# A change to a kernel

A Trainium2 kernel in raw Bass. Each change is traced through the code before it is run; then its result is given, and at the end why.

## The inputs

From the reference program:

~~~python
D_MODEL = 1024
BATCH = 1
SEQ = 1024
DEPTH = 1
DEC_BATCH = 8
DEC_SEQ = 1
PAST_LEN = 8192
PAGE_SIZE = 128
N_MEM = 256
CHUNK = 64
CONV_W = 4
EPS = 1e-6
GDN_HEADS = 8
GDN_DK = 128
GDN_DV = 128
GDN_QK = GDN_HEADS * GDN_DK
GDN_V = GDN_HEADS * GDN_DV
GDN_CONV_CH = 2 * GDN_QK + GDN_V
SSM_DINNER = 2 * D_MODEL
SSM_HEADDIM = 64
SSM_HEADS = SSM_DINNER // SSM_HEADDIM
SSM_GROUPS = 8
SSM_DSTATE = 128
SSM_BC = SSM_GROUPS * SSM_DSTATE
SSM_CONV_CH = SSM_DINNER + 2 * SSM_BC
X_HEADS = 4
X_HEADDIM = D_MODEL // X_HEADS
D_FF = 4 * D_MODEL
IN_SPLITS = (GDN_CONV_CH, GDN_V, GDN_HEADS, GDN_HEADS, SSM_DINNER, SSM_CONV_CH, SSM_HEADS, D_MODEL, D_MODEL)
IN_COLS = GDN_CONV_CH + GDN_V + 2 * GDN_HEADS + SSM_DINNER + SSM_CONV_CH + SSM_HEADS + 2 * D_MODEL
kernel_name = "hybrid_gdn_ssd_memxattn_step"
~~~

The reference program's inputs, by name, type and shape:

~~~text
x_prompt: float32 [1, 1024, 1024]
x_sample: float32 [8, 1, 1024]
mem_prompt: float32 [1, 256, 1024]
state_gdn_conv: float32 [1, 8, 3, 3072]
state_gdn: float32 [1, 8, 8, 128, 128]
state_ssm_conv: float32 [1, 8, 3, 4096]
state_ssm: float32 [1, 8, 32, 64, 128]
cache_mem_k: float32 [1, 8, 256, 4, 256]
cache_mem_v: float32 [1, 8, 256, 4, 256]
g_mix: float32 [1, 1024]
w_in: float32 [1, 1024, 12336]
gdn_conv_w: float32 [1, 4, 3072]
gdn_A_log: float32 [1, 8]
gdn_dt_bias: float32 [1, 8]
gdn_norm_w: float32 [1, 128]
w_gdn_up: float32 [1, 1024, 1024]
ssm_conv_w: float32 [1, 4, 4096]
ssm_conv_b: float32 [1, 4096]
ssm_dt_bias: float32 [1, 32]
ssm_A_log: float32 [1, 32]
ssm_D: float32 [1, 32]
ssm_norm_w: float32 [1, 2048]
w_ssm_up: float32 [1, 2048, 1024]
w_out: float32 [1, 1024, 1024]
g_mem: float32 [1, 1024]
w_mk: float32 [1, 1024, 1024]
w_mv: float32 [1, 1024, 1024]
g_x: float32 [1, 1024]
w_cq: float32 [1, 1024, 1024]
w_co: float32 [1, 1024, 1024]
g_ff: float32 [1, 1024]
w_ff_up: float32 [1, 1024, 4096]
w_ff_down: float32 [1, 4096, 1024]
g_final: float32 [1024]
~~~

## The kernel

This version passes the check below. Parts that the changes do not touch are left out, as marked.

~~~python
from contextlib import ExitStack
import concourse.bass as bass
from concourse import mybir
F32 = mybir.dt.float32
F32R = mybir.dt.float32r
ALU = mybir.AluOpType
ACT = mybir.ActivationFunctionType
AX_X = mybir.AxisListType.X
P = 128
def wait(eng, sem, value):
    if isinstance(value, int) and value <= 0:
        return
# ... lines 13 to 27 left out
    def before(self, name, it=0):
        b, n = self.place[name]
        return self.base[b] + it * self.per[b] + n
    def after(self, name, it=0):
# ... lines 32 to 53 left out
def hybrid_step(nc, io):
    x_prompt, x_sample, mem_prompt = io["x_prompt"], io["x_sample"], io["mem_prompt"]
    T, D = x_prompt.shape[1:]
    NB = x_sample.shape[0]
    NT = T + NB
    KT = D // P
    NC = T // P
# ... lines 61 to 68 left out
    SG_N = 8
    HPG = SH_N // SG_N
# ... lines 71 to 85 left out
    with ExitStack() as ctx:
        place = {}
        def sb(name, cols, rows=P):
# ... lines 89 to 103 left out
        ident = sb("ident", P)
        ones = sb("ones", P)
        triu = sb("triu", P)
        eps = sb("eps", 1)
# ... lines 108 to 137 left out
        cut = [0]
# ... lines 139 to 195 left out
        y8sq_ready, ysq_ready, yroot_ready, yrn_ready, ys_ready, bc8_ready = (
            sem(n) for n in ("y8sq_ready", "ysq_ready", "yroot_ready", "yrn_ready", "ys_ready", "bc8_ready"))
# ... lines 198 to 219 left out
        cut[0] = 0
# ... lines 221 to 243 left out
        cut[0] = XH_AT
# ... lines 245 to 247 left out
        cut[0] = 0
# ... lines 249 to 275 left out
        cut[0] = raw_at
# ... lines 277 to 283 left out
        cut[0] = 0
# ... lines 285 to 289 left out
        cut[0] = raw_at
# ... lines 291 to 293 left out
        cut[0] = 0
# ... lines 295 to 305 left out
        yo8 = [yt[:, 2 * T + q * NB:2 * T + (q + 1) * NB] for q in range(2)]
# ... lines 307 to 314 left out
        bc8 = table(2 * P)[0:NB, :]
        SST = [table(2 * P), gh[:, 0:2 * P]]
        shx, snw, ecs = table(2 * 17), table(2), table(NC * HPG)
        scw = table(4 * 29).rearrange("p (u r) -> p u r", u=4)
        ssq, srn = table(NC), table(NC)
        xdts, ysm, y8, sq8, r8, z8 = (table(2 * NB) for _ in range(6))
        assert tcut[0] <= (7 + NB) * P
        cut[0] = 0
# ... lines 323 to 343 left out
        M_N, XH_N = io["cache_mem_k"].shape[2], io["cache_mem_k"].shape[3]
# ... lines 345 to 347 left out
        cut[0] = KT * NT
# ... lines 349 to 381 left out
        wh, wl = ([wparts[:, (2 * part_ + i) * KT * P:(2 * part_ + i + 1) * KT * P] for i in range(2)]
                  for part_ in range(2))
# ... lines 384 to 391 left out
        cut[0] = KT * NT
# ... lines 393 to 413 left out
        names = ["rw", "tk0", "tk1", "s8", "tv0", "tv1",
                 "kk0", "kk1", "qk0", "qk1", "tq0", "tq1", "t8", "y0", "y1"]
# ... lines 416 to 427 left out
        names += [("od", 5), ("n8", 3), ("to0", 6), ("to1", 7)]
        gdn_plan = Banks(setup_plan.next_base(), names)
        FILL = {"rw": 8, "norm": 8, "turn": 8, "kkqk": 8, "scan": 4, "decode": 8, "level": 4}
        STEPS = ["rw", "norm", "turn", "kkqk"] + [f"level{L}" for L in range(1, 7)] \
            + [f"scan{c}" for c in range(NC)] + ["decode"]
        LAST_FILL = {"rw": 8, "norm": 6, "turn": 6, "kkqk": 4, "scan": 3, "decode": 0, "level": 0}
        def fills(step, table=FILL):
# ... lines 435 to 444 stand in the diff
        def sfills(step):
            n = lambda s: SFILL[s.rstrip("0123456789")]
            i = SSTEPS.index(step)
            return sum(n(s) for s in SSTEPS[:i]), sum(n(s) for s in SSTEPS[:i + 1])
        KV_N, MEM_T = 2 * KT, 2 * MT
        KFILL = {"cb": 12, "decode": 28, "norm": 16}
        KSTEPS = ["cb"] + [f"scan{c}" for c in range(NC)] + ["fs", "decode", "norm"]
# ... lines 452 to 454 left out
        assert kfills("norm")[1] == KV_N * KT
        mem_plan = Banks(ssm_plan.next_base(SG_N), ["xst", "xr8", "qt0", "qt1"])
# ... lines 457 to 477 left out
        W_KV = W_SSM + 6 * SG_N
# ... lines 479 to 483 left out
        A_KV = A_SSM + 18 * SG_N
# ... lines 485 to 499 left out
        SQ_F = SQ_SSM + 2 * SG_N
# ... lines 501 to 503 left out
        def cols(ap, c):
            return ap[:, c * P:(c + 1) * P]
        def half(ap, j):
            return ap[:, j * 512:(j + 1) * 512].rearrange("p (c i) -> p c i", c=4)
        def spread(col, n=P):
            return col.unsqueeze(2).broadcast_to([col.shape[0], col.shape[1], n])
        def per_chunk(mat, n):
            return mat.unsqueeze(1).broadcast_to([mat.shape[0], n, mat.shape[1]])
        SETUP_ENDS = 5
        @block.sync
        def _(sp):
# ... lines 515 to 524 left out
            for n, name in enumerate(["g_mix", "g_mem", "g_x", "g_ff"]):
# ... lines 526 to 576 left out
            def body(h, after):
                head_slab(h + 1, 1)
                wait(sp, sdec_stored, h * 16)
                sd_load(h)
                head_slab(h + 1, 2)
                wait(sp, qg_ready, h + 1)
                gb_load(h + 1)
                head_slab(h + 1, 3)
                if after:
                    head_slab(h + 2, 0)
# ... lines 587 to 641 left out
            def row_stores(g):
                sp.wait_ge(bank_taken[ssm_plan.bank("rw")], ssm_plan.after("rw", g))
# ... lines 644 to 650 left out
            def stores(g):
# ... lines 652 to 661 left out
                for q in range(2):
# ... lines 663 to 666 left out
                    sp.dma_start(tile[:, T:NT], yo8[q]).then_inc(yb_stored, 16)
# ... lines 668 to 686 left out
            def body(g, first, more, then):
                if not more:
                    sp.wait_ge(proj_full, 3 * W_KV)
                    sp.dma_start(memtok, mem_prompt[0].rearrange("(t p) c -> p t c", p=P)).then_inc(mem_loaded, 16)
                    kv_slab(1)
                row_stores(g)
                if not first:
                    stores(g - 1)
                if more:
                    ssm_slab(g + 1, 2)
                wait(sp, ssd_stored, 32 * g)
                ssd_load(g)
                if more:
                    ssm_slab(g + 1, 3)
                if not more:
                    kv_slab(2)
                csb_load(g, 3)
                if more:
                    ssm_slab(g + 1, 4)
                    ssm_slab(g + 1, 5)
                    csb_load(g + 1, 1)
                    csb_load(g + 1, 2)
                if then:
                    ssm_slab(g + 2, 0)
                elif more:
                    kv_slab(0)
                if more:
                    csb_load(g + 1, 0)
                if then:
                    ssm_slab(g + 2, 1)
# ... lines 717 to 727 left out
            sp.wait_ge(yb_stored, 64 * SG_N // 2)
# ... lines 729 to 742 left out
            sp.wait_ge(yb_stored, 64 * SG_N)
# ... lines 744 to 800 left out
            for q in range(FQ_N):
                part_ = slice(q * KT * P, (q + 1) * KT * P)
# ... lines 803 to 816 left out
        def _(pe):
            def hand(plan, name, it, mms):
                b = plan.bank(name)
                wait(pe, bank_taken[b], plan.before(name, it))
                for mm in mms(psum[:, b, :]):
                    last = mm
                last.then_inc(bank_full[b], 1)
            def taken(plan, name, it=0):
                pe.wait_ge(bank_taken[plan.bank(name)], plan.after(name, it))
# ... lines 826 to 931 left out
            def body(h, more):
                def fill(step, part=None):
                    a, z = fills(step, FILL if more else LAST_FILL)
                    if part is not None:
                        mid = (a + z) // 2
                        a, z = ((a, mid), (mid, z))[part]
                    if more:
                        qkvg(h + 1, a, z)
                    else:
                        gate_steps(a, z)
# ... lines 942 to 1080 left out
            def bcxz(g, m0, m1):
                project_parts(6 * g, W_SSM, m0, m1, lambda u, n: (proj_taken, 18 * g + (A_SSM + 3 * u + n - 2)),
                              6 * [(xh, xl)])
            bcxz(0, 24, 144)
            bT, xT0, xT1, cT = sconv
            def memory_rows():
                pe.wait_ge(memtok_scaled, MT)
                for m in range(MEM_T):
                    t, j, b = m // 2, m % 2, m % 3
                    wait(pe, memt_taken, m - 2)
                    for i in range(4):
                        mm = pe.transpose(psum[:, b, i * P:(i + 1) * P],
                                          memtok[:, t, (4 * j + i) * P:(4 * j + i + 1) * P], ident[:, :])
# ... lines 1094 to 1106 left out
            def memory_tokens():
                pe.wait_ge(proj_taken, A_UPB)
                for m in range(2 * MEM_T):
# ... lines 1110 to 1113 left out
                    for i in range(4):
                        at_k = (4 * j + i) * M_N + t * P
                        mm = pe.transpose(psum[:, m % 3, i * P:(i + 1) * P], src[:, at_k:at_k + P], ident[:, :])
# ... lines 1117 to 1141 left out
            def body(g, more):
                def fill(step):
                    if more:
                        bcxz(g + 1, *sfills(step))
                    elif step == "tx":
                        memory_rows()
                    elif step in KSTEPS:
                        keys_values(*kfills(step))
                pe.wait_ge(proj_taken, 18 * g + (A_SSM + 18))
                hand(G, "rw", g, lambda bk: (
                    pe.transpose(bk[0:11, u * P:(u + 1) * P], sraw[u][:, T:T + 11], ident[:, :]) for u in range(4)))
                fill("rw")
                pe.wait_ge(sx_ready, 4 * g + 1)
                for j in range(2):
                    hand(G, f"tb{j}", g, lambda bk, j=j: (
                        pe.transpose(cols(bk, i), cols(bT, 4 * j + i), ident[:, :]) for i in range(4)))
                fill("tb")
                pe.wait_ge(sx_ready, 4 * g + 3)
                for j in range(4):
                    hand(G, f"tx{j}", g, lambda bk, j=j: (
                        pe.transpose(cols(bk, i), cols(sconv[1 + i % 2], 2 * j + i // 2), ident[:, :])
                        for i in range(4)))
                fill("tx")
                pe.wait_ge(sx_ready, 4 * g + 4)
                hand(G, "t8", g, lambda bk: (
                    pe.transpose(bk[0:NB, i * P:(i + 1) * P], t[:, T:NT], ident[:, :]) for i, t in enumerate((bT, cT))))
# ... lines 1168 to 1171 left out
                fill("cb")
                taken(G, "tb1", g)
                taken(G, "tx3", g)
                for c in range(NC):
# ... lines 1176 to 1180 left out
                    def outputs(bk, c=c):
# ... lines 1182 to 1185 left out
                        if c:
                            taken(G, f"su{c - 1}", g)
                            yield pe.matmul(bk[:, 2 * P:4 * P], cols(cT, c), SST[c % 2], start=True, stop=True)
                    hand(G, f"y{c}", g, outputs)
                    if c == 1:
                        pe.wait_ge(z_ready, 2 * g + 2)
# ... lines 1192 to 1211 stand in the diff
                    for q in range(2)))
                if not more:
                    fill("norm")
                for p in range(4):
                    pe.wait_ge(ys_ready, NC * g + 2 * p + 2)
                    hand(G, f"to{p}", g, lambda bk, p=p: (
                        pe.transpose(cols(bk, i), yt[:, (2 * p + i % 2) * 2 * P + (i // 2) * P:][:, 0:P], ident[:, :])
                        for i in range(4)))
            body(0, True)
            with pe.Fori(1, SG_N - 1) as g:
                body(g, True)
            body(SG_N - 1, False)
# ... lines 1224 to 1228 left out
            for b in range(3, 6):
                pe.wait_ge(bank_taken[b], ssm_plan.next_base(SG_N)[b])
# ... lines 1231 to 1272 left out
            def project_all(base, before, hi, lo, ready=None, beside=()):
                for i in range(max(1, len(beside))):
                    project3(2 * i, base, lambda u, n: before(2 * i, u, n), hi, lo, ready if i == 0 else None)
                    if beside:
                        beside[i]()
                with pe.Fori(max(1, len(beside)), KT // 2) as pair:
# ... lines 1279 to 1283 left out
            project_all(W_CQ, lambda j, u, n: (sum_taken, V_CO - 2 + n) if isinstance(j, int) and j + u == 0 else
                        (proj_taken, 3 * j + (A_CQ + 3 * u + n - 2)), xBv, xlow0,
                        ready=lambda k: (xl_ready, k + 1), beside=(x_sums,))
# ... lines 1287 to 1289 left out
            for j in range(2):
                hand(G, f"qt{j}", 0, lambda bk, j=j: (
                    pe.transpose(bk[0:NB, i * P:(i + 1) * P], qT[:, (4 * j + i) * NT + T:(4 * j + i + 1) * NT],
                                 ident[:, :]) for i in range(4)))
# ... lines 1294 to 1307 left out
            for h, s in HALVES:
                pe.wait_ge(p_ready, 2 * h + s + 1)
                for t in range(MT):
                    hand(G, f"pt{t}_{h}{s}", 0, lambda bk, t=t, s=s: (
                        pe.transpose(cols(bk, c), pr[s][:, c, t * P:(t + 1) * P], ident[:, :]) for c in range(4)))
# ... lines 1313 to 1315 left out
                hand(G, f"st_{h}{s}", 0, lambda bk, s=s: (
                    pe.transpose(bk[0:XH_N, t * P:(t + 1) * P], s8[s][:, t, :], ident[:, :]) for t in range(MT)))
# ... lines 1318 to 1345 left out
            for q in range(FQ_N):
                base, v0, a0 = W_FU + 2 * KT * q, V_FU + V_Q * q, A_END + A_Q * q
                project_all(base, lambda j, u, n: (sum_taken, v0 - 2 + n) if isinstance(j, int) and j + u == 0 else
                            (proj_taken, 3 * j + (a0 + 3 * u + n - 2)), xFv, xlowv,
                            ready=(lambda k: (xl_ready, KT + k + 1)) if q == 0 else None,
                            beside=(ff_sums, ff_spread) if q == 0 else ())
# ... lines 1352 to 1361 left out
        def _(act):
# ... lines 1363 to 1366 left out
            def move(plan, name, it, dst, src, func=ACT.Copy, **kw):
                act.activation(dst, src(got(plan, name, it)), func, **kw).then_inc(bank_taken[plan.bank(name)], 1)
# ... lines 1369 to 1403 left out
            def roots_of(i):
# ... lines 1405 to 1408 left out
                if i == 2:
                    act.wait_ge(xs8_ready, 1)
                    root = act.activation(stat[0:NB, NC:NC + 1], stat[0:NB, NC:NC + 1], ACT.Sqrt, scale=1.0 / D,
                                          bias=eps[0:NB, :])
# ... lines 1413 to 1443 left out
            act.activation(rows72[64:72, :], raw72[64:72, :], ACT.Exp, scale=-1.0).then_inc(act_to_dve, 1)
# ... lines 1445 to 1479 left out
            def stores(h):
                act.wait_ge(bank_taken[G.bank("su7")], G.after("su7", h))
# ... lines 1482 to 1494 left out
            def gate_tile(pair, u, n):
                tg = (gbst if u % 2 else tgate)[u // 2]
                act.wait_ge(proj_full, 18 * pair + (3 * (W_UPA + u) + n + 1))
                act.activation(tg[:, n * GW:(n + 1) * GW], psum[:, n, 0:GW], ACT.Tanh, scale=0.5).then_inc(proj_taken, 1)
# ... lines 1499 to 1502 left out
            def body(h, first, more):
                def evac(step):
                    a, z = fills(step, FILL if more else LAST_FILL)
                    if more:
                        evacuate(h + 1, a // 8, z // 8)
                    else:
                        for m in range(a // 8, z // 8):
                            gate_tile(0, m // 3, m % 3)
# ... lines 1511 to 1514 left out
                act.wait_ge(bank_taken[G.bank("rw")], G.after("rw", h))
# ... lines 1516 to 1531 left out
                act.activation(kroot, krec, ACT.Sqrt).then_inc(kroot_ready, 1)
                act.wait_ge(dec_diff, h + 1)
                act.activation(dec1, dec1, ACT.Exp, scale=-1.0).then_inc(dec_exp, 1)
# ... lines 1535 to 1574 left out
                act.activation(oroot, osum, ACT.Sqrt).then_inc(oroot_ready, 1)
# ... lines 1576 to 1590 left out
            def gates(pair, first, last):
                def outputs_high(part_):
                    act.wait_ge(oa_stored, 16 * GH_N)
                    act.wait_ge(oa_loaded[part_], 16 * 4)
                    for k in range(4 * part_, 4 * part_ + 4):
                        act.activation(rounded(oah[:, k, :]), oraw[:, k, :], ACT.Copy).then_inc(oah_ready, 1)
                for u in range(2 if first else 0, 6):
                    for n in range(3):
# ... lines 1599 to 1607 left out
                        if first and (u, n) in ((2, 2), (3, 0)):
# ... lines 1609 to 1618 left out
            def evacuate(g, a, z):
                for m in range(a, z):
# ... lines 1621 to 1629 left out
                    else:
                        act.activation(zraw[u - 4][:, n * GW:(n + 1) * GW], psum[:, n, 0:GW], ACT.Copy, scale=0.5
                                       ).then_inc(proj_taken, 1)
            def stanh(g, u):
                if u < 4:
                    act.wait_ge(sconv_done, 4 * g + u + 1)
                    wait(act, stanh_used, 4 * g + u)
                    act.activation(stnh, sconv[u], ACT.Tanh).then_inc(stanh_ready, 1)
                else:
                    act.wait_ge(proj_taken, 18 * g + (A_SSM + 3 * u + 3))
                    if not (isinstance(g, int) and g == 0):
                        act.wait_ge(bank_full[G.bank("tz3")], G.after("tz3", g - 1))
                        act.wait_ge(yz_ready, 4 * g)
                    act.activation(zs[u - 4], zraw[u - 4], ACT.Tanh).then_inc(ztanh_ready, 1)
            for u in range(6):
# ... lines 1645 to 1647 left out
                if 0 < u < 5:
                    stanh(0, u - 1)
            stanh(0, 4)
            stanh(0, 5)
            p_out = io["p_ssm"][0, 0].rearrange("(i r) p n -> (r p) i n", r=2)
            def decays(g, q):
                act.wait_ge(csb_loaded[q % 3], 16 * g + 16 if q in (1, 2) else 32 * g + 16 * (q // 3 + 1))
                tile = mlq[q]
                for i in range(2 * HPG):
                    r, c = i // 2, 2 * q + i % 2
                    ins = act.activation(cols(tile, i), cols(tile, i), ACT.Relu, scale=-1.0,
                                         bias=shs[:, HPG * c + r:HPG * c + r + 1])
                ins.then_inc(relu_ready, 1)
                act.wait_ge(relu_ready, 4 * g + q + 1)
                act.activation(tile, tile, ACT.Exp, scale=-1.0).then_inc(sdec_exp, 1)
            def squares(g, c):
                act.wait_ge(yz_ready, 4 * g + c // 2 + 1)
                act.activation(xdd[:, 2 * P * c:2 * P * (c + 1)], yt[:, 2 * P * c:2 * P * (c + 1)], ACT.Square,
                               accum_out=ssq[:, c:c + 1]).then_inc(ysq_ready, 1)
            def memory_squares():
# ... lines 1668 to 1672 left out
                act.activation(mstat[:, :], mstat[:, :], ACT.Sqrt, scale=1.0 / D, bias=eps[:, :]).then_inc(mroot_ready, 1)
                act.wait_ge(mrn_ready, 1)
                for t in range(MT):
                    act.activation(memtok[:, t, :], memtok[:, t, :], ACT.Copy, scale=mrn[:, t:t + 1]
                                   ).then_inc(memtok_scaled, 1)
            def memory_rows():
                for m in range(MEM_T):
                    t, j, b = m // 2, m % 2, m % 3
                    act.wait_ge(memt_full, m + 1)
                    for i in range(4):
                        k = 4 * j + i
                        ins = act.activation(mn[:, k, t * P:(t + 1) * P], psum[:, b, i * P:(i + 1) * P], ACT.Copy,
                                             scale=vt[:, v_mem + k:v_mem + k + 1])
# ... lines 1686 to 1699 left out
            def body(g, first, more, then):
                def evac(step):
                    if more:
                        a, z = sfills(step)
                        evacuate(g + 1, a // 8, z // 8)
                    elif step in KSTEPS:
                        a, z = kfills(step)
                        keys_values(a // KT, z // KT)
                wait(act, srw_stored, 96 * g)
                wait(act, stf_stored, 32 * g)
                move(G, "rw", g, srw[0:11, :], lambda bk: bk[0:11, :])
                evac("rw")
# ... lines 1712 to 1721 stand in the diff
                act.activation(ecs, shs[:, 0:NC * HPG], ACT.Exp).then_inc(ecs_ready, 1)
                decays(g, 1)
                evac("tx")
                if more:
                    high_weights((6 * g, W_SSM + 8))
# ... lines 1727 to 1733 stand in the diff
                        decays(g, 3)
                    if more and c in (2, 4, 6):
                        stanh(g + 1, c // 2 - 1)
                    if c >= 2:
# ... lines 1738 to 1766 stand in the diff
            with act.Fori(1, SG_N - 2) as g:
                body(g, False, True, True)
            body(SG_N - 2, False, True, False)
            body(SG_N - 1, False, False, False)
            for s_ in (ssd_stored, stf_stored):
                act.wait_ge(s_, 32 * SG_N)
            act.wait_ge(yb_stored, 64 * SG_N)
            act.wait_ge(srw_stored, 96 * SG_N)
# ... lines 1775 to 1777 left out
            def residual_tile(k, v0, accs, acc, sq, hi, gain):
# ... lines 1779 to 1781 left out
                if hi is not None:
                    act.activation(rounded(hi[:, k, :]), x1v[:, k, :], ACT.Copy, scale=vt[:, gain + k:gain + k + 1]
# ... lines 1784 to 1813 left out
            move(G, "xst", 0, xstat, lambda bk: bk[:, 0:9], ACT.Sqrt, scale=1.0 / D, bias=eps[:, :])
# ... lines 1815 to 1825 left out
            for j in range(2):
                move(G, f"qt{j}", 0, qtok[0:NB, j * 512:(j + 1) * 512], lambda bk: bk[0:NB, :])
            G = attn_plan
            def weights(h, s):
                act.wait_ge(mx_ready, 2 * h + s + 1)
                for i in range(2):
                    bk = got(G, f"sc{i}_{h}{s}")
                    for c in range(2):
                        n = 2 * i + c
                        ins = act.activation(pr[s][:, n, :], bk[:, c * M_N:(c + 1) * M_N], ACT.Exp,
                                             scale=xsc[:, 4 * s + n:4 * s + n + 1], bias=nmx[s][:, n:n + 1],
# ... lines 1837 to 1839 left out
                for i in range(2):
                    move(G, f"qb{i}_{h}{s}", 0, qrep[s][:, i * 512:(i + 1) * 512], lambda bk: bk)
            weights(0, 0)
            weights(0, 1)
            for h, s in HALVES:
                for t in range(MT):
                    move(G, f"pt{t}_{h}{s}", 0, PT[:, t, :], lambda bk: bk)
# ... lines 1847 to 1849 left out
                move(G, f"st_{h}{s}", 0, e4[s][0:XH_N, :], lambda bk: bk[0:XH_N, 0:M_N], ACT.Exp,
                     scale=x_scale, bias=mx4[s][0:XH_N, :], accum_out=sm4[s][0:XH_N, :])
                for k in range(2):
                    part_ = (2 * h + k) * NT + s * 512
                    act.activation(rounded(atB[:, part_:part_ + 512]), got(G, f"o{k}_{h}{s}"), ACT.Copy
                                   ).then_inc(ohi_ready, 1)
                move(G, f"pb_{h}{s}", 0, pT8[s], lambda bk: bk[:, 0:MT * XH_N])
# ... lines 1857 to 1868 left out
            for j in range(4):
                relu(j, 0)
                if j == 1:
                    move(G, "fst", 0, xstat, lambda bk: bk[:, 0:9], ACT.Sqrt, scale=1.0 / D, bias=eps[:, :])
# ... lines 1873 to 1888 left out
        def _(dve):
# ... lines 1890 to 1896 left out
            def taken(plan, name, it=0):
                dve.wait_ge(bank_taken[plan.bank(name)], plan.after(name, it))
            def do(ins):
                lane.step(ins)
                lane.settle()
# ... lines 1902 to 2007 left out
            def mix(h, u):
                dve.wait_ge(tanh_ready, 4 * h + u + 1)
                src, dst = (conv[u], conv[u]) if u < 3 else (ggr, ggs)
                out_ready, n = (qkv_ready, 3 * h + u + 1) if u < 3 else (gate_ready, h + 1)
                dve.scalar_tensor_tensor(out=dst, in0=tnh[u % 2 if u < 3 else 1], scalar=1.0, in1=src,
                                         op0=ALU.add, op1=ALU.mult).then_inc(out_ready, 1)
                dve.wait_ge(out_ready, n)
                dve.sem_inc(tanh_used, 1)
# ... lines 2016 to 2031 left out
            def body(h, more):
                def beside(step):
                    for m in BESIDE.get(step, ()) if more else ():
                        if isinstance(m, str):
                            mix(h + 1, int(m[-1]))
                        else:
                            if m == (0, 0):
                                dve.wait_ge(cw_ready, h + 2)
                            convolve(h + 1, *m)
# ... lines 2041 to 2056 left out
                dve.reciprocal(krec, krec).then_inc(krec_ready, 1)
# ... lines 2058 to 2089 left out
                give(G, "t8", dve.tensor_copy(k8[0:NB, :], got(G, "t8", h)[0:NB, 0:P]))
# ... lines 2091 to 2111 left out
                for S in range(1, 4):
# ... lines 2113 to 2116 left out
                    beside(f"level{2 * S - 1}")
                    beside(f"level{2 * S}")
                for c in range(NC):
# ... lines 2120 to 2132 left out
                    beside(f"scan{c}")
# ... lines 2134 to 2141 left out
                do(dve.reciprocal(orec, oroot))
# ... lines 2143 to 2145 left out
                taken(G, "n8", h)
                do(dve.reciprocal(ro8, ro8))
# ... lines 2148 to 2152 left out
                for j in range(2):
                    bk = got(G, f"to{j}", h)
# ... lines 2155 to 2157 left out
                    give(G, f"to{j}", ins)
                for j in range(2):
                    taken(G, f"to{j}", h)
                dve.sem_inc(oa_ready, 1)
                beside("end")
# ... lines 2163 to 2172 left out
            def gated(pair, i, first):
                if not first:
# ... lines 2175 to 2195 left out
            def conv_columns(g):
# ... lines 2197 to 2199 left out
                dve.tensor_copy(scw[:, 3:4, :], ctv[:, bass.ds(g + (GT_N + nx + SG_N), 1), :])
# ... lines 2201 to 2205 left out
            def mix(g, u):
                if u < 4:
                    dve.wait_ge(stanh_ready, 4 * g + u + 1)
                    dve.scalar_tensor_tensor(out=sconv[u], in0=stnh, scalar=1.0, in1=sconv[u],
                                             op0=ALU.add, op1=ALU.mult).then_inc(sx_ready, 1)
                    dve.wait_ge(sx_ready, 4 * g + u + 1)
                    dve.sem_inc(stanh_used, 1)
                else:
                    dve.wait_ge(ztanh_ready, 2 * g + u - 3)
                    dve.scalar_tensor_tensor(out=zs[u - 4], in0=zs[u - 4], scalar=1.0, in1=zraw[u - 4],
                                             op0=ALU.add, op1=ALU.mult).then_inc(z_ready, 1)
            conv_columns(0)
            dve.wait_ge(scw_ready, 1)
            for u in range(4):
                for i in range(CW):
                    convolve(0, u, i)
                mix(0, u)
# ... lines 2223 to 2230 stand in the diff
                            mix(g + 1, int(m[-1]))
                        else:
                            if m == (0, 0):
                                dve.wait_ge(scw_ready, g + 2)
                            convolve(g + 1, *m)
                lane.restart()
                wait(dve, ssd_ready, g)
                wait(dve, sdec_exp, 4 * g)
                dve.tensor_copy(shs, sh[:, bass.ds(g * 4 * NC * HPG, 4 * NC * HPG)]).then_inc(shs_ready, 1)
# ... lines 2240 to 2245 stand in the diff
                                    for i in range(4))
                skip = dcol[:, bass.ds(g * HPG, HPG)].unsqueeze(1).broadcast_to([P, 2, HPG]).unsqueeze(3).broadcast_to(
                    [P, 2, HPG, HD])
                def by_pair(t, j):
                    return t[:, 512 * j:512 * (j + 1)].rearrange("p (c r e) -> p c r e", c=2, r=HPG)
                for j in range(4):
                    bk = got(G, f"tx{j}", g).rearrange("p (c r e) -> p c r e", c=2, r=HPG)
                    for t, dst in ((dt, xdt), (dtd, xdd)):
                        dve.tensor_tensor(by_pair(dst, j), bk,
                                          t[:, 2 * j:2 * j + 2, :].unsqueeze(3).broadcast_to([P, 2, HPG, HD]), ALU.mult)
                dve.wait_ge(shx_ready, g + 1)
                for q in range(2):
                    dve.tensor_scalar(y8[:, q * NB:(q + 1) * NB], sconv[1 + q][:, T:NT], shx[:, 17 * q + 16:17 * q + 17],
# ... lines 2259 to 2262 left out
                if not more:
                    dve.wait_ge(mroot_ready, 1)
                    dve.reciprocal(mrn[:, :], mstat[:, :]).then_inc(mrn_ready, 1)
                dve.wait_ge(x_used, g + 1)
                mix(g, 4)
                mix(g, 5)
# ... lines 2269 to 2276 left out
                give(G, "t8", dve.tensor_copy(bc8, got(G, "t8", g)[0:NB, 0:2 * P]))
                taken(G, "t8", g)
# ... lines 2279 to 2282 left out
                taken(G, "cb0", g)
                taken(G, "cb1", g)
                def weights(q):
# ... lines 2286 to 2289 left out
                    beside(f"weights{q}")
# ... lines 2291 to 2296 left out
                for c in range(NC):
                    bk = got(G, f"su{c}", g)
                    new = SST[(c + 1) % 2]
                    if c == 0:
                        ins = dve.tensor_copy(new, bk[:, 0:2 * P])
                    else:
                        taken(G, f"su{c - 1}", g)
                        do(dve.tensor_tensor(new.rearrange("p (r e) -> p r e", r=HPG),
                                             SST[c % 2].rearrange("p (r e) -> p r e", r=HPG),
# ... lines 2306 to 2329 left out
                    beside(f"scan{c}")
# ... lines 2331 to 2337 left out
                for j in range(2):
                    bk = got(G, f"bb{j}", g).rearrange("p (b n) -> p b n", b=4)
                    for q in range(2):
                        part = ssd[:, (q * NB + 4 * j) * P:(q * NB + 4 * j + 4) * P]
                        last_read(f"bb{j}", q, dve.tensor_tensor(
# ... lines 2343 to 2348 stand in the diff
                        part = ssd[:, (q * NB + 4 * j) * P:(q * NB + 4 * j + 4) * P]
                        last_read(f"cc{j}", q, dve.tensor_tensor(stmp, part, bk, ALU.mult))
                        do(dve.tensor_reduce(ysm[:, q * NB + 4 * j:q * NB + 4 * j + 4],
                                             stmp.rearrange("p (b n) -> p b n", b=4), AX_X, ALU.add))
# ... lines 2353 to 2380 stand in the diff
            def low_part(lo, raw, hi, ready, count, done):
                dve.wait_ge(ready, count)
                dve.tensor_tensor(rounded(lo), raw, hi, ALU.subtract).then_inc(done, 1)
            def mixed(j, i):
                first = isinstance(j, int) and j == 0
                for n in range(3):
                    if first:
# ... lines 2388 to 2393 left out
                    bank = n + 3 * i if first else n
# ... lines 2395 to 2446 left out
            dve.reciprocal(xrn, xstat).then_inc(xrn_ready, 1)
# ... lines 2448 to 2460 left out
            def masked_query(h, s):
                dve.tensor_tensor(qm[s][0:NB, :], qtok[0:NB, :],
                                  ident[0:NB, h * 2 + s:h * 2 + s + 1].broadcast_to([NB, D]), ALU.mult
# ... lines 2464 to 2470 left out
            def shares(h, s):
                taken(G, f"sc1_{h}{s}")
                dve.reciprocal(prs[s], psm[s]).then_inc(rs_ready, 1)
# ... lines 2474 to 2498 left out
            def low_output(h, s):
                for k in range(2):
                    bk = got(G, f"o{k}_{h}{s}")
                    dve.wait_ge(ohi_ready, 4 * h + 2 * s + k + 1)
                    part_ = slice((2 * h + k) * NT + s * 512, (2 * h + k) * NT + s * 512 + 512)
# ... lines 2504 to 2537 left out
            dve.reciprocal(xrn, xstat).then_inc(xrn_ready, 1)
# ... lines 2539 to 2587 left out
        def _(pool):
            lane = Lane(pool, pool_step)
            def do(ins):
                lane.step(ins)
                lane.settle()
# ... lines 2593 to 2597 left out
            pool.affine_select(out=ident[:, :], in_=ones[:, :], pattern=[[-1, P]], compare_op=ALU.is_equal,
                                  fill=0.0, base=0, channel_multiplier=1).then_inc(ident_ready, 1)
# ... lines 2600 to 2604 left out
            do(pool.affine_select(out=triu[:, :], in_=ones[:, :], pattern=[[1, P]], compare_op=ALU.is_ge,
                                  fill=0.0, base=0, channel_multiplier=-1))
            b8 = bd8[:, :].rearrange("p (b e) -> p b e", b=NB)
            do(pool.affine_select(out=b8, in_=b8, pattern=[[-1, NB], [0, P]], compare_op=ALU.is_equal,
                                  fill=0.0, base=0, channel_multiplier=1))
            ex = expand[0:32, :].rearrange("p (h e) -> p h e", h=SH_N)
            do(pool.affine_select(out=ex, in_=ex, pattern=[[-1, SH_N], [0, HD]], compare_op=ALU.is_equal,
                                  fill=0.0, base=0, channel_multiplier=1))
            do(pool.memset(lvl[:, :], 0.0))
            for L in range(7):
# ... lines 2615 to 2618 left out
                do(pool.affine_select(out=m, in_=m, pattern=[[-2 * b, nblk], [0, b]], compare_op=ALU.is_ge,
                                      fill=0.0, base=-b, channel_multiplier=1))
                do(pool.affine_select(out=m, in_=m, pattern=[[2 * b, nblk], [0, b]], compare_op=ALU.is_ge,
                                      fill=0.0, base=2 * b - 1, channel_multiplier=-1))
# ... lines 2623 to 2634 left out
            def body(h, more):
                lane.restart()
                low_weights((4 * h, 5))
                for i, d in enumerate((dec1, dec2)):
                    pool.wait_ge(dec_exp, 2 * h + i + 1)
                    waited()
                    dv = d.rearrange("p (c i) -> p c i", c=NC)
                    pool.affine_select(out=dv, in_=dv, pattern=[[0, NC], [-1, P] if i == 0 else [1, P]],
                                       compare_op=ALU.is_gt if i == 0 else ALU.is_ge, fill=0.0, base=0,
                                       channel_multiplier=1 if i == 0 else -1).then_inc(dec_masked, 1)
                for j in range(2):
                    pool.wait_ge(bank_taken[G.bank(f"kk{j}")], G.after(f"kk{j}", h))
                for S in range(4):
                    if S == 2:
                        pool.wait_ge(bank_full[G.bank("y1")], G.after("y1", h))
                        pool.wait_ge(x0_ready, 2 * h + 2)
                    elif S > 2:
                        pool.wait_ge(bank_full[G.bank("p1_1")], G.after("p1_1", h))
                    waited()
                    pool.tensor_tensor(
                        aml[S % 2].rearrange("p (c i) -> p c i", c=NC), amat.rearrange("p (c i) -> p c i", c=NC),
                        per_chunk(cols(lvl, S), NC), ALU.mult).then_inc(am_ready, 1)
                    if more and S in (2, 3):
                        low_weights((4 * h, 4 + S))
                    elif S == 3:
                        low_weights((4 * h, 6))
                pool.wait_ge(hs_ready, h + 1)
                pool.wait_ge(sdec_loaded, 16 * h + 16)
                sdv = sdec.rearrange("p (b e) -> p b e", b=NB)
                pool.tensor_tensor(sdv, sdv, spread(hs8[:, 0:NB]), ALU.mult).then_inc(sd_ready, 1)
                if more:
                    low_weights((4 * h, 8))
# ... lines 2667 to 2683 left out
            def body(g, more, then):
                lane.restart()
                for index in range(7, 11):
                    if more:
                        low_weights((6 * g, W_SSM + index))
                pool.wait_ge(shx_ready, g + 1)
                pool.wait_ge(ssd_loaded, 32 * g + 32)
                for q in range(2):
                    sv = ssd[:, q * NB * P:(q + 1) * NB * P].rearrange("p (b n) -> p b n", b=NB)
                    ins = pool.tensor_tensor(sv, sv, spread(shx[:, 17 * q + NB:17 * q + 2 * NB]), ALU.mult)
                ins.then_inc(ssd_ready, 1)
                for index in range(11, 12 + then):
                    if more:
                        low_weights((6 * g, W_SSM + index))
# ... lines 2698 to 2784 left out
~~~

## The check

Each version is built for the chip and then run in the instruction-level simulator with its race detector on. The run must end, and the outputs must be finite and agree with the reference within bounds. A version can fail by a data race, a semaphore race, a deadlock, NaN or inf, wrong values, a read of memory that it has not written, or a refusal by the build. The simulator fills memory that was never written with NaN and refuses most reads of bytes that still belong to an earlier tile.

## Change 1, to the kernel above

~~~diff
--- before.py
+++ after.py
@@ -435,10 +435,11 @@
             n = lambda s: table[s.rstrip("0123456789")]
             i = STEPS.index(step)
             return sum(n(s) for s in STEPS[:i]), sum(n(s) for s in STEPS[:i + 1])
-        snames = ["rw"] + ["tb0", "tb1", "tx0", "tx1", "tx2", "tx3", "t8", "cb0", "cb1"]
+        snames = [("rw", 7)] + ["tb0", "tb1", "tx0", "tx1", "tx2", "tx3", "t8", "cb0", "cb1"]
         for c in range(NC):
             snames += [(f"su{c}", 5 + c % 2), (f"y{c}", 3 + c % 2)] + ([(f"tz{c // 2}", 7)] if c % 2 else [])
-        snames += [("fs", 7), "bb0", "bb1", "cc0", "cc1", "n8", "to0", "to1", "to2", "to3"]
+        snames += [("fs", 7)] + [(f"{n}{j}", 3 + 2 * i + j) for i, n in enumerate(("bb", "cc")) for j in range(2)] \
+            + [("n8", 7)] + [(f"to{p}", 3 + p) for p in range(4)]
         ssm_plan = Banks(gdn_plan.next_base(GH_N), snames)
         SFILL = {"rw": 8, "tb": 8, "tx": 16, "cb": 24, "scan": 8, "fs": 8, "decode": 0, "norm": 16}
         SSTEPS = ["rw", "tb", "tx", "cb"] + [f"scan{c}" for c in range(NC)] + ["fs", "decode", "norm"]
@@ -1192,20 +1193,31 @@
                     if c % 2:
                         hand(G, f"tz{c // 2}", g, lambda bk, c=c: (
                             pe.transpose(cols(bk, i), cols(zs[i % 2], c - 1 + i // 2), ident[:, :]) for i in range(4)))
-                    fill(f"scan{c}")
-                taken(G, "su7", g)
-                hand(G, "fs", g, lambda bk: (
-                    pe.transpose(bk[:, i * P:(i + 1) * P], cols(SST[0], i), ident[:, :]) for i in range(2)))
-                fill("fs")
+                    if c < NC - 1:
+                        fill(f"scan{c}")
+                def spread_rows(part_, j):
+                    hand(G, f"{('bb', 'cc')[part_]}{j}", g, lambda bk: (
+                        pe.matmul(cols(bk, i), ident[0:NB, 4 * j + i:4 * j + i + 1].broadcast_to([NB, P]),
+                                  bc8[:, part_ * P:(part_ + 1) * P], start=True, stop=True) for i in range(4)))
+                def final_state():
+                    taken(G, "su7", g)
+                    hand(G, "fs", g, lambda bk: (
+                        pe.transpose(bk[:, i * P:(i + 1) * P], cols(SST[0], i), ident[:, :]) for i in range(2)))
                 pe.wait_ge(bc8_ready, g + 1)
-                for part_, name in enumerate(("bb", "cc")):
-                    for j in range(2):
-                        hand(G, f"{name}{j}", g, lambda bk, j=j, part_=part_: (
-                            pe.matmul(cols(bk, i), ident[0:NB, 4 * j + i:4 * j + i + 1].broadcast_to([NB, P]),
-                                      bc8[:, part_ * P:(part_ + 1) * P], start=True, stop=True) for i in range(4)))
-                fill("decode")
                 if more:
+                    first = sfills(f"scan{NC - 1}")[0]
+                    for i in range(4):
+                        spread_rows(i // 2, i % 2)
+                        bcxz(g + 1, first + 4 * i, first + 4 * i + 4)
+                    final_state()
                     fill("norm")
+                else:
+                    fill(f"scan{NC - 1}")
+                    final_state()
+                    fill("fs")
+                    for i in range(4):
+                        spread_rows(i // 2, i % 2)
+                    fill("decode")
                 pe.wait_ge(y8sq_ready, g + 1)
                 hand(G, "n8", g, lambda bk: (
                     pe.matmul(bk[:, 0:NB], ones[:, :], sq8[:, q * NB:(q + 1) * NB], start=(q == 0), stop=(q == 1))
@@ -1712,10 +1724,13 @@
                 for j in range(2):
                     move(G, f"tb{j}", g, half(btok, j), lambda bk: bk.rearrange("p (c i) -> p c i", c=4))
                 if not more:
+                    stanh(g, 3)
                     memory_squares()
                     memory_rows()
                 act.wait_ge(shs_ready, g + 1)
                 decays(g, 0)
+                if more and not first:
+                    stanh(g, 3)
                 evac("tb")
                 if more:
                     high_weights((6 * g, W_SSM + 7))
@@ -1727,7 +1742,8 @@
                 decays(g, 2)
                 evac("cb")
                 for c in range(NC):
-                    evac(f"scan{c}")
+                    if c < NC - 1:
+                        evac(f"scan{c}")
                     if more and c in (0, 2, 5):
                         high_weights((6 * g, W_SSM + (9, 10, 11)[c // 2]))
                     if c == 2:
@@ -1738,29 +1754,31 @@
                         squares(g, c - 2)
                 for c in range(NC - 2, NC):
                     squares(g, c)
+                act.wait_ge(ysq_ready, NC * g + NC)
+                act.activation(ssq, ssq, ACT.Sqrt, scale=1.0 / (2 * P), bias=eps[:, :]).then_inc(yroot_ready, 1)
+                evac(f"scan{NC - 1}")
+                if more:
+                    evac("fs")
                 act.wait_ge(srw_stored, 96 * g + 96)
                 move(G, "fs", g, stf, lambda bk: bk[:, 0:2 * P])
                 act.wait_ge(bank_taken[G.bank("fs")], G.after("fs", g))
                 for q in range(2):
                     act.dma_start(p_out[:, bass.ds(2 * g + q, 1)].rearrange("p o n -> p (o n)"), cols(stf, q)
                                   ).then_inc(stf_stored, 16)
-                evac("fs")
+                if not more:
+                    evac("fs")
                 if then:
                     high_weights((6 * g, W_SSM + 12))
-                if more:
-                    stanh(g + 1, 3)
-                act.wait_ge(ysq_ready, NC * g + NC)
-                act.activation(ssq, ssq, ACT.Sqrt, scale=1.0 / (2 * P), bias=eps[:, :]).then_inc(yroot_ready, 1)
-                evac("decode")
-                move(G, "n8", g, r8[:, 0:NB], lambda bk: bk[:, 0:NB], ACT.Sqrt, scale=1.0 / (2 * P), bias=eps[:, :])
                 act.wait_ge(yrn_ready, g + 1)
                 for c in range(NC):
                     part_ = yt[:, 2 * P * c:2 * P * (c + 1)]
                     act.activation(part_, part_, ACT.Copy, scale=srn[:, c:c + 1]).then_inc(ys_ready, 1)
+                evac("decode")
+                move(G, "n8", g, r8[:, 0:NB], lambda bk: bk[:, 0:NB], ACT.Sqrt, scale=1.0 / (2 * P), bias=eps[:, :])
                 evac("norm")
                 if more:
-                    stanh(g + 1, 4)
-                    stanh(g + 1, 5)
+                    for u in range(4, 6):
+                        stanh(g + 1, u)
                 else:
                     memory_tokens()
             body(0, True, True, True)
@@ -2223,8 +2241,8 @@
             BESIDE_S = {"weights0": [(0, 0)], "weights1": [(0, 1)], "weights2": [(0, 2), (0, 3)],
                         "scan0": [(1, 0)], "scan1": [(1, 1)], "scan2": [(1, 2)],
                         "scan3": [(1, 3), "mix0"], "scan4": [(2, 0)], "scan5": [(2, 1), (2, 2), "mix1"],
-                        "scan6": [(2, 3)], "scan7": [(3, 0), (3, 1), (3, 2), (3, 3), "mix2"], "end": ["mix3"]}
-            def body(g, more):
+                        "scan6": [(2, 3)], "norm": ["mix2", (3, 0)], "end": [(3, 1), (3, 2), (3, 3)]}
+            def body(g, first, more):
                 def beside(step):
                     for m in BESIDE_S.get(step, ()) if more else ():
                         if isinstance(m, str):
@@ -2240,6 +2258,8 @@
                 dve.wait_ge(shs_ready, g + 1)
                 do(dve.tensor_copy(snw, vt[:, bass.ds(2 * g + v_ssm, 2)]))
                 dve.tensor_copy(shx, dtx[:, bass.ds(g * 34, 34)]).then_inc(shx_ready, 1)
+                if not first:
+                    mix(g, 3)
                 if more:
                     conv_columns(g + 1)
                 cs, dt, dtd, dch = (shs[:, i * NC * HPG:(i + 1) * NC * HPG].rearrange("p (c r) -> p c r", c=NC)
@@ -2343,6 +2363,8 @@
                             stmp.rearrange("p (b n) -> p b n", b=4), bk,
                             spread(xdts[:, q * NB + 4 * j:q * NB + 4 * j + 4]), ALU.mult))
                         do(dve.tensor_tensor(part, part, stmp, ALU.add))
+                dve.wait_ge(yroot_ready, g + 1)
+                dve.reciprocal(srn, ssq).then_inc(yrn_ready, 1)
                 for j in range(2):
                     bk = got(G, f"cc{j}", g)
                     for q in range(2):
@@ -2353,28 +2375,28 @@
                 do(dve.tensor_tensor(y8, y8, ysm, ALU.add))
                 do(dve.tensor_tensor(y8, y8, z8, ALU.mult))
                 dve.tensor_tensor(sq8, y8, y8, ALU.mult).then_inc(y8sq_ready, 1)
-                dve.wait_ge(yroot_ready, g + 1)
-                dve.reciprocal(srn, ssq).then_inc(yrn_ready, 1)
-                beside("end")
-                taken(G, "n8", g)
-                do(dve.reciprocal(r8[:, NB:2 * NB], r8[:, 0:NB]))
-                dve.wait_ge(ysq_ready, NC * g + NC)
-                for q in range(2):
-                    dve.scalar_tensor_tensor(out=yo8[q], in0=y8[:, q * NB:(q + 1) * NB], scalar=snw[:, q:q + 1],
-                                             in1=r8[:, NB:2 * NB], op0=ALU.mult, op1=ALU.mult)
+                beside("norm")
                 for p in range(4):
                     bk = got(G, f"to{p}", g)
                     for q in range(2):
                         ins = dve.tensor_scalar(yt[:, 512 * p + 2 * P * q:512 * p + 2 * P * (q + 1)], bk[:, 2 * P * q:2 * P * (q + 1)],
                                                 snw[:, q:q + 1], None, ALU.mult)
                     give(G, f"to{p}", ins)
+                taken(G, "n8", g)
+                do(dve.reciprocal(r8[:, NB:2 * NB], r8[:, 0:NB]))
+                dve.wait_ge(ysq_ready, NC * g + NC)
+                for q in range(2):
+                    ins = dve.scalar_tensor_tensor(out=yo8[q], in0=y8[:, q * NB:(q + 1) * NB], scalar=snw[:, q:q + 1],
+                                                   in1=r8[:, NB:2 * NB], op0=ALU.mult, op1=ALU.mult)
+                do(ins)
                 for p in range(4):
                     taken(G, f"to{p}", g)
                 dve.sem_inc(yb_ready, 1)
-            body(0, True)
+                beside("end")
+            body(0, True, True)
             with dve.Fori(1, SG_N - 1) as g:
-                body(g, True)
-            body(SG_N - 1, False)
+                body(g, False, True)
+            body(SG_N - 1, False, False)
             dve.drain().then_inc(phase_done, 1)
             dve.wait_ge(phase_done, 20)
             lane.restart()
~~~

### Trace

1. Hunks in diff order.
 - Bank plan: "rw" is pinned to 7, bb0/bb1/cc0/cc1 to 3/4/5/6, "n8" to 7, to0..to3 to 3..6. The strings tb0..cb1 keep automatic placement.
 - PE tail: bb/cc spreads come before "fs" and interleave with `bcxz` in quarters when `more`; the old order is split out for the last group.
 - ACT head: `stanh(g, 3)` now runs in group g's own body, before `memory_squares` in the last body and after `decays(g, 0)` otherwise.
 - ACT scan: `evac(f"scan{c}")` for c = 7 leaves the loop.
 - ACT tail: the `ssq` root precedes the scan7 and fs evacuations; the `ys` scaling precedes `evac("decode")` and n8.
 - DVE `BESIDE_S`: mix2 and (3,0) go to "norm", (3,1)..(3,3) to "end"; mix3 leaves the table.
 - DVE head: `mix(g, 3)` if not first.
 - DVE tail: `srn` reciprocal between bb and cc; to* before n8; `do(ins)` on `yo8`; "end" after `yb_ready`.

2. Does per-bank order agree between plan and PE? Bank 3 ends y6, bb0, to0; bank 4 y7, bb1, to1; bank 5 su6, cc0, to2; bank 6 su7, cc1, to3; bank 7 tz3, fs, n8, then rw of the next group. PE with `more` issues bb0, bb1, cc0, cc1, fs, n8, to0..3. The last body issues fs, bb, cc, n8, to. Both keep each bank's sequence, and `wait(pe, bank_taken[b], plan.before(name, it))` serialises the users. On bank 7 the takers are ACT (rw, fs, n8) and DVE (tz among others), but each hand waits for the preceding take, so no count can be met by two increments. Automatic placement is in left-out lines; the users ask `plan.bank(name)`, including sync's `bank_taken[ssm_plan.bank("rw")]`, so the seen lines carry no stale bank number.

3. Do the fills still total? The sum is 8+8+16+24+64+8+0+16 = 144. `sfills("scan7")[0]` is 8+8+16+24+56 = 112. Four quarters cover 112..128, which is scan7's 8 and fs's 8; `fill("norm")` then covers 128..144. Nothing is skipped or doubled. `project_parts` is left out; a part of 4 begins or ends half-way through an 8-step tile, as qkvg's scan fill of 4 also does. The spread matmuls between halves write banks 3..6, while projections use `psum[:, n, ...]` with n in 0..2. By the Trainium skill's PSUM page a first matmul clears bits only in its own bank, so an open projection group is not disturbed.

4. Can PE and ACT block each other at the tail, with `more`? PE after tz3 waits `bc8_ready`, which DVE gives before the scan. bb0 needs y6 taken, then half of tile 14 (112//8). Tile 14 needs `proj_taken` for tiles through 11; ACT has evacuated through 13 at scan6. bb1 (y7 taken) completes tile 14. cc0 (su6) and cc1 (su7) complete tile 15, which needs tiles through 12. ACT meanwhile runs squares 0..7, which need only `yz_ready`, then the root, then evacuates 14 and 15. DVE's su7/y7 takes do not wait for those evacuations. No ring forms.

5. Next, fs and norm. PE's fs follows cc1 and su7; ACT moves it after evacuating 15. PE's tiles 16 and 17 need evacuations through 13 and 14, both earlier. DVE does bb, waits `yroot_ready` (given before ACT's evacuations), raises `yrn_ready`, does cc, then `y8sq_ready`. ACT scales all chunks, then takes n8. PE's n8 needs fs taken and y8sq; to* need `ys_ready`. DVE's to* come before its `taken(G, "n8", g)`, yet n8 is taken by ACT without needing to*. That chain ends.

6. Last body. KFILL decode ends at 112 because norm is 16 of 128, so norm is tiles 14 and 15. Tile 15 needs evacuations through 12, and `evac("decode")` reaches 13 before ACT waits for n8. ACT's decode evacuation now sits after `yrn_ready`; that needs bb0 and bb1 only, and PE hands those before `fill("decode")`. scan7's evacuation sits after squares, whose y7 and tz3 PE hands before that fill. Clear.

7. Is `stanh` u = 3 issued once for each group, in step with its semaphores? Group 0: the prologue's `if 0 < u < 5: stanh(0, u - 1)` gives u = 0..3, and DVE's prologue does `mix(0, u)` for four; first bodies add none. Groups 1..6 take the `more and not first` arm, group 7 the `not more` arm. DVE does `mix(g, 3)` for 1..7. For g = 4: `sconv_done` must reach 20, given at the end of body 3; `stanh_used` must reach 19, given by mix2 at "norm" of body 3; DVE waits `stanh_ready` 20. Sequence u = 0,1,2 at c = 2,4,6, then 3 in the next body, is monotone.

8. Could DVE's `mix(g, 3)` wait for an ACT that waits for DVE? Before it ACT does rw, tb0, tb1, `shs_ready`, `decays(g, 0)`. tb needs `sx_ready` 4g+1, given in the previous body; `shs_ready` precedes the mix in DVE; the decays need a load whose request is in the previous sync body. rw needs n8 of g-1, taken by ACT itself. PE's tx needs 4g+3, given by mix2 at "norm"; only from t8 on is 4g+4 needed, after the mix. In the last body ACT's `memory_rows` waits for PE behind tx; `stanh(g, 3)` stands before it, so DVE is released. This order is the one that avoids a ring.

9. Are late convolutions overwritten or stale? (3,0) writes `sconv[3]` at "norm"; group g's readers of cT are t8, cb and the y matmuls, all finished before DVE took y7. (3,1)..(3,3) read `sraw[3]` and `scw`. `conv_columns(g + 1)` in the next body follows `mix(g, 3)`, whose `stanh_ready` wait implies `sconv_done` for u = 3, so `scw` is not rewritten early. `sraw[3]` is refilled by tiles 9..11, at scan2..4, on ACT after its own `stanh(g, 3)`, which waited for the same count. In the last body the memory writes by ACT likewise follow that wait. The sync load of `memtok` waits on `proj_full`; its address lines are left out, so overlap with other storage cannot be read here.

10. `stnh` is single: u = 2 is held from c = 6 until mix2 at "norm", and the next writer waits `stanh_used`. Held longer, not overwritten.

11. `yo8` is now written after to*. Formerly the later to* takes covered it before `yb_ready`; now `do(ins)` settles the second write, and the strict FIFO queue puts the first before it. to* write `yt` 512p..512p+511, read by transposes whose bank is already full. `srn` is rewritten only after `yroot_ready` g+1, which ACT issues after last group's scaling; `ssq` is next written by ACT after `yrn_ready`. Operands and shapes of moved instructions are unchanged.

12. Weighing: no fault found. The riskiest change is `mix(g, 3)` crossing the body boundary; it is closed by `dve.wait_ge(stanh_ready, 4 * g + u + 1)` together with ACT's `sconv_done` wait, and in the last body by placing `stanh(g, 3)` before `memory_rows`. What remains is left-out aliasing and `project_parts`. The forecast is a pass.

Verdict before the run: it passes the check (chance of passing: 81 in 100).

### Result

The version passed the check. It also gave the right result on a Trainium2 chip.

## Why change 1 passed

A near version deadlocked:

~~~text
DeadlockException: Deadlock detected!
simulate(): machine quiescent with 50 timeline(s) still parked — deadlock:
  core 0 I-14164: parked on SemWait { wait: SyncWait { sync_type: semaphore, id: 238, ant_name: Some("mrn_ready"), wait_mode: sem_ge_imm, wait_value: Some(1), wait_reg: None }, receive_overhead_ns: 8 }
  core 0 I-17042: parked on SemWait { wait: SyncWait { sync_type: semaphore, id: 202, ant_name: Some("stanh_ready"), wait_mode: sem_ge_imm, wait_value: Some(32), wait_reg: None }, receive_overhead_ns: 7 }
[cut]
~~~

From that version to this one:

~~~diff
--- before.py
+++ after.py
@@ -1725,9 +1725,10 @@
                     move(G, f"tb{j}", g, half(btok, j), lambda bk: bk.rearrange("p (c i) -> p c i", c=4))
                 if not more:
+                    stanh(g, 3)
                     memory_squares()
                     memory_rows()
                 act.wait_ge(shs_ready, g + 1)
                 decays(g, 0)
-                if not first:
+                if more and not first:
                     stanh(g, 3)
                 evac("tb")
~~~

The place most easily broken is the wait that `mix(g, 3)` puts at the head of DVE's body. For g = 7, `dve.wait_ge(stanh_ready, 4 * g + u + 1)` waits for 32. Only further down the same body does DVE issue `dve.reciprocal(mrn[:, :], mstat[:, :]).then_inc(mrn_ready, 1)`. ACT's `memory_squares()` contains `act.wait_ge(mrn_ready, 1)`.

In the passing version ACT runs `stanh(g, 3)` before `memory_squares()` in the last body. That raises `stanh_ready` to 32, DVE passes the mix and later reaches the reciprocal.

The near version guards one late call with `if not first:`, after `memory_squares()`, `memory_rows()` and `decays(g, 0)`. In the last body ACT parks on `mrn_ready` ≥ 1 and DVE on `stanh_ready` ≥ 32. The message shows both values, and it does not name engines; the code gives them. Each increment stands behind the other's wait, so no schedule escapes. The rule comes from the code's program order on two in-order queues, and the message confirms it.

Groups 1 to 6 skip the memory work, so the call after `decays(g, 0)` is safe there, as the passing run shows.

The trace in hindsight. The forecast was right. Step 8 decided it: it asked whether DVE's `mix(g, 3)` could wait for an ACT that waits for DVE, and closed it with `stanh(g, 3)` standing first. It looked at `memory_rows` and PE behind tx; the run's ring is `mrn_ready` inside `memory_squares()`, which the trace did not mention.

Recounted: 144 fills, scan7 from 112, tiles 9 to 11 at scan2 to scan4, and 20, 19, 20 for g = 4 all hold.

Steps 2, 3, 6 and 9 lean on left-out lines (automatic banks, `project_parts`, `keys_values`, `memtok` storage). The simulator pass settles those doubts for the checker; the chip run gave the right result.

To carry over. When a wait moves to the head of a consumer's loop body, check in the special first and last bodies that the producer's matching increment precedes every wait on something the consumer issues later in that body.
